# A change to a kernel

A Trainium2 kernel in raw Bass. Each change is traced through the code before it is run; then its result is given, and at the end why.

## The inputs

From the reference program:

~~~python
D_MODEL = 2048
BATCH = 1
SEQ = 256
DEPTH = 1
CONV_CH = 1024
CONV_K = 31
N_HEADS = 8
QK_NOPE = 128
QK_ROPE = 64
V_HEAD = 128
QK_HEAD = QK_NOPE + QK_ROPE
Q_LORA = 768
KV_LORA = 512
ATTN_CH = N_HEADS * V_HEAD
MIX_WIDTH = CONV_CH + ATTN_CH
IN_COLS = 2 * CONV_CH + Q_LORA + KV_LORA + QK_ROPE
ROPE_THETA = 10000.0
Q_BLOCK = 128
D_FF = ((8 * D_MODEL // 3 + 255) // 256) * 256
EPS = 1e-6
POOL_WIDTH = D_MODEL // 2
POOL_WINDOWS = (2, 4, 8, 16)
POOL_GROUP = POOL_WIDTH // len(POOL_WINDOWS)
LRU_WIDTH = D_MODEL // 2
LRU_HEADS = 8
LRU_HEAD_DIM = LRU_WIDTH // LRU_HEADS
CONV_WIDTH = 4
LRU_C = 8.0
MIX_WIDTH_2 = POOL_WIDTH + LRU_WIDTH
IN_PROJ_WIDTH = POOL_WIDTH + 2 * LRU_WIDTH
PEER_HEADS = 8
PEER_N_KEYS = 128
PEER_N_EXPERTS = PEER_N_KEYS * PEER_N_KEYS
PEER_D_KEY = 256
PEER_HALF = PEER_D_KEY // 2
PEER_TOPK = 16
PEER_CHUNK = 128
_drawn_inputs = setup_inputs
def setup_inputs(seed=0):
    out = dict(first_inputs(seed))
    for name, value in second_inputs(seed + 1).items():
        if name != "x":
            out[name + "_2"] = value
    return out
def setup_inputs(seed=0):
    import zlib
    import numpy as np
    out = dict(_drawn_inputs(seed))
    spreads = {}
    factors = {'conv_ln_b': 3.154,
     'norm1_g_2': 3.928,
     'pool_b_2': 7.617,
     'pool_scale_2': 18.987,
     'conv_b_2': 12.506,
     'gate_a_b_2': 64.0,
     'gate_x_b_2': 50.406,
     'norm2_g_2': 30.272,
     'norm_f_g_2': 7.851}
    for name, (base, spread) in spreads.items():
        noise = np.random.default_rng([zlib.crc32(name.encode()), seed]).standard_normal(out[name].shape)
        drawn = base * np.exp(spread * noise) if base else spread * noise
        out[name] = __import__('jax').numpy.asarray(drawn.astype(out[name].dtype))
    for name, factor in factors.items():
        out[name] = (out[name] * factor).astype(out[name].dtype)
    return out
~~~

## The kernel

This version passes the check below. Parts that the changes do not touch are left out, as marked.

~~~python
from contextlib import ExitStack
import numpy as np
import concourse.bass as bass
from concourse import mybir
ALU = mybir.AluOpType
ACT = mybir.ActivationFunctionType
AX = mybir.AxisListType
F32 = mybir.dt.float32
F32R = mybir.dt.float32r
I32 = mybir.dt.int32
U32 = mybir.dt.uint32
P = 128
S = 256
TT = S // P
D = 2048
DT = D // P
# ... lines 17 to 34 left out
PH = 8
# ... lines 36 to 59 left out
ROWS_AT = {0: range(2), 2: range(2, 4), 8: range(4, 6), 20: range(6, 7), 24: range(7, 9), 31: range(9, 11), 37: range(11, 13),
           43: range(13, ROWS_ALL)}
ROWS_FREE = {2: 1, 8: 2, 20: 4, 24: 5, 31: 6, 37: 7, 43: PH}
def row_buffers():
    before, uses, count, plan = {}, {}, {}, []
    ring, base = [], 0
    for j, what in enumerate(ROW_ORDER):
        if j in ROWS_AT:
            turn = (j - base) % len(ring) if ring else 0
            ring, base = [*ROWS_AT[j], *ring[turn:], *ring[:turn]], j
        b = ring[(j - base) % len(ring)]
# ... lines 71 to 74 left out
        before[b] = (user, count[user])
    return plan
ROW_PLAN = row_buffers()
RING = 4
UNIT = 2048
KU = 8
# ... lines 81 to 83 left out
def unit_plan():
# ... lines 85 to 91 left out
    for name, n, split in seq:
        unit[name], piece[name], plain[name] = len(free), n_piece, n_plain
        for _ in range(n):
            loads.append({"uq": 4}.get(name, 1) + (loads[-RING] if len(loads) >= RING else 0))
# ... lines 96 to 111 left out
PARAM_TILES = (
    (("pre_mix_norm", 16), ("q_norm", 6), ("kv_norm", 4), ("conv_b", 8), ("conv_ln_g", 8), ("conv_ln_b", 8),
# ... lines 114 to 119 left out
def param_columns():
    at, col = {}, 0
    for tile in PARAM_TILES:
        for name, rows in tile:
            at[name] = col
            col += rows
    return at, col
def build(nc, A, out):
    PC, NPARAM = param_columns()
    with ExitStack() as ctx:
# ... lines 130 to 134 left out
        for name, words in (("raw", RING * UNIT), ("whi", 4 * 1024), ("wlo", 4 * 1024), ("xhi", DT * S), ("xlo", DT * S),
                            ("res", DT * S), ("tmp", DT * S), ("mix", DT * S), ("arena", 10240), ("rest", 4736), ("spare", 960)):
# ... lines 137 to 140 left out
        raw = sb("raw", "raw", 0, [P, RING, UNIT])
        whi = sb("whi", "whi", 0, [P, 4, KU, P], F32R)
        wlo = sb("wlo", "wlo", 0, [P, 4, KU, P], F32R)
        x_split = sb("x_split", "xhi", 0, [P, DT, 2, S], F32R)
        xhi, xlo = x_split[:, :, 0, :], x_split[:, :, 1, :]
        res = sb("res", "res", 0, [P, DT, S])
        tmp = sb("tmp", "tmp", 0, [P, DT, S])
        mix = sb("mix", "mix", 0, [P, DT, S])
# ... lines 149 to 174 left out
        conv_a = sb("conv_a", "arena", 0, [P, CT, S])
        conv_u = sb("conv_u", "arena", 2048, [P, CT, CPAD + S])
        q_lat = sb("q_lat", "arena", 4336, [P, QLT, S])
        kv_lat = sb("kv_lat", "arena", 5872, [P, KVT, S])
        k_raw = sb("k_raw", "arena", 6896, [P, S])
        sig = sb("sig", "arena", 7152, [P, 2, 2, S])
        sq_ln = sb("sq_ln", "arena", 2048, [P, CT, S])
        rot = sb("rot", "arena", 7152, [P, HEADS // 2, S])
        mean_b = sb("mean_b", "arena", 8176, [P, S])
        angle = sb("angle", "arena", 8432, [P, S])
        cosT = sb("cosT", "arena", 8688, [P, S])
        sinT = sb("sinT", "arena", 8944, [P, S])
        k_pe = sb("k_pe", "arena", 9200, [P, S])
        q_nope = sb("q_nope", "wlo", 2048, [P, HEADS, S])
        q_pe = sb("q_pe", "whi", 3072, [P, HEADS // 2, S])
        k_nope = sb("k_nope", "xlo", 0, [P, HEADS, S])
        v_tok = sb("v_tok", "xlo", 2048, [P, TT, HEADS * VH])
        h_split = sb("h_split", "arena", 0, [P, HCH, 2, S], F32R)
        hhi, hlo = h_split[:, :, 0, :], h_split[:, :, 1, :]
        silu = sb("silu", "arena", 2 * HCH * S, [P, 2, S])
        hid = sb("hid", "arena", 2 * HCH * S + 2 * S, [P, 2, S])
        LPAD = LCONV - 1
        p_u = sb("p_u", "arena", 0, [P, 8, WMAX + S])
        l_x = sb("l_x", "arena", 2176, [P, 8, LPAD + S])
        l_i = sb("l_i", "arena", 2176, [P, 8, S])
        l_gelu = sb("l_gelu", "arena", 4248, [P, 8, S])
        l_xc = sb("l_xc", "arena", 6296, [P, 8, S])
        win = sb("win", "arena", 8344, [P, WMAX + S])
        win2 = sb("win2", "arena", 8616, [P, WMAX + S])
        edge = sb("edge", "arena", 8888, [P, len(POOL_WINDOWS), WMAX])
        p_d = tmp[:, 0:8, :]
        l_m = tmp[:, 8:16, :]
        l_r = mix[:, 8:16, :]
        acc = sb("acc", "arena", 0, [P, TT, D])
# ... lines 209 to 222 stand in the diff
        work = sb("work", "spare", 0, [P, 2, NKEY])
        cand = sb("cand", "spare", 256, [P, TOPK * TOPK])
        cand2 = sb("cand2", "spare", 512, [P, TOPK * TOPK])
        top_v = sb("top_v", "spare", 768, [P, 2, TOPK])
        top_i = sb("top_i", "spare", 800, [P, 2, TOPK], U32)
        top_f = sb("top_f", "spare", 832, [P, 2, TOPK])
        ctop = sb("ctop", "spare", 864, [P, TOPK])
        cpos = sb("cpos", "spare", 880, [P, TOPK], U32)
        cposi = sb("cposi", "spare", 896, [P, 2, TOPK], I32)
        cposf = sb("cposf", "spare", 928, [P, 2, TOPK])
        pl_all = ctx.enter_context(nc.psum_tensor("pl", [P, 2048], F32))
        pg_all = ctx.enter_context(nc.psum_tensor("pg", [P, 2048], F32))
        pl = [pl_all[:, n * 512:(n + 1) * 512] for n in range(4)]
        pg = [pg_all[:, n * 512:(n + 1) * 512] for n in range(4)]
        def parts(pair):
            v = pl_all[:, pair * 1024:(pair + 1) * 1024].rearrange("p (f h s) -> p f h s", f=2, h=2)
            return v[:, :, 0, :], v[:, :, 1, :]
        z_tok = pg_all
        pnorm = pg[3][:, 0:S]
        x_in = [sem(f"x_in{c}") for c in range(4)]
        x_gain = sem("x_gain")
        x_pairs = sem("x_pairs")
        freq_read = sem("freq_read")
        par_in = sem("par_in")
        pos_in = sem("pos_in")
        slot_full = [sem(f"slot_full{n}") for n in range(RING)]
        w_hi = sem("w_hi")
# ... lines 250 to 296 left out
        z_scaled = sem("z_scaled")
# ... lines 298 to 323 left out
        out2_ready = sem("out2_ready")
        out2_added = sem("out2_added")
# ... lines 326 to 369 left out
        def col(name, t=0, n=1):
            return par[:, PC[name] + t:PC[name] + t + n]
        def conv_tap(k, c):
            return col("conv_w_lo", k * CT + c) if k < 16 else col("conv_w_hi", (k - 16) * CT + c)
        def plain(unit, *shape):
            n = int(np.prod(shape))
            v = raw[:, unit % RING, 0:n]
# ... lines 377 to 385 left out
        def _(sp):
            for c in range(4):
                sp.dma_start(res[:, 4 * c:4 * c + 4, :], A["x"][:, 4 * c:4 * c + 4, :]).then_inc(x_in[c], 16)
            sp.dma_start(par[:], A["par"]).then_inc(par_in, 16)
            def slot_free(unit, i=None, step=0):
                if unit < RING:
                    return
                split, count = FREE[unit - RING]
                s = w_lo if split else plain_used
                if i is None:
                    sp.wait_ge(s, count)
                else:
                    sp.wait_ge(s, i * step + (count - step))
            def split_unit(unit, src, k=KU):
                dst = raw[:, unit % RING, 0:k * CG].rearrange("p (k c) -> p k c", k=k)
                sp.dma_start(dst, src).then_inc(slot_full[unit % RING], 16)
            def block_of(w, k0, k, cols, c=CG):
                return w[0, k0 * P:(k0 + k) * P, cols:cols + c].rearrange("(k p) c -> p k c", p=P)
            def group(unit, w, cols):
                for half in range(2):
                    slot_free(unit + half)
                    split_unit(unit + half, block_of(w, half * KU, KU, cols))
            def groups(unit, n, parts, halves_first=False):
                for m in range(4):
                    j, half = (m % 2, m // 2) if halves_first else (m // 2, m % 2)
                    w, cols, step, k0, k = parts[j]
                    slot_free(unit + m)
                    split_unit(unit + m, block_of(w, k0 + half * k, k, cols), k)
                with sp.Fori(1, n) as i:
                    for j, (w, cols, step, k0, k) in enumerate(parts):
                        for half in range(2):
                            u = unit + 2 * j + half
                            slot_free(u + RING, i, 8)
                            src = w[0, (k0 + half * k) * P:(k0 + (half + 1) * k) * P, bass.ds(i * step + cols, CG)]
                            split_unit(u, src.rearrange("(k p) c -> p k c", p=P), k)
            for u in range(UNIT0["kraw"] + 1):
                slot_free(u)
                sp.dma_start(raw[:, u % RING, :], A["w_in"][u]).then_inc(slot_full[u % RING], 16)
                if u == 3:
                    sp.dma_start(angle[:].bitcast(I32), A["positions"].broadcast_to([P, S])).then_inc(pos_in, 16)
            for n in range(HEADS // 2):
                u = UNIT0["ukv"] + n
                c = 2 * (NOPE + VH)
                slot_free(u)
                sp.dma_start(plain(u, KVT, c), block_of(A["w_ukv"], 0, KVT, n * c, c)).then_inc(slot_full[u % RING], 16)
            for m in range(HEADS):
                u, n, half = UNIT0["uq"] + m, m // 2, m % 2
                slot_free(u)
                w = plain(u, QLT // 2, 2 * QK)
                for a in range(2):
                    for at, c, m in ((a * NOPE, 0, NOPE), (2 * NOPE + a * ROPE, NOPE, ROPE)):
                        src = block_of(A["w_uq"], half * QLT // 2, QLT // 2, (2 * n + a) * QK + c, m)
                        sp.dma_start(w[:, :, at:at + m], src).then_inc(slot_full[u % RING], 16)
            groups(UNIT0["out1"], 4, [(A["w_out"], j * CG, 2 * CG, 0, KU) for j in range(2)], True)
            for j, (t0, n) in enumerate(CHUNKS):
                groups(UNIT0[f"gu{j}"], n // 2, [(A[w], t0 * P, CG, 0, KU) for w in ("w_gate", "w_up")], j == 0)
                groups(UNIT0[f"down{j}"], 4, [(A["w_down"], a * CG, 2 * CG, t0, n // 2) for a in range(2)])
            for m in range(4):
                u = UNIT0["in2a"] + m
                slot_free(u)
                split_unit(u, block_of(A["w_in_2"], m // 2 * KU, KU, IN2_COLS[m % 2]))
            for n in range(2, 8):
                group(UNIT0["in2a"] + 2 * n, A["w_in_2"], IN2_COLS[n])
            for n, w in enumerate(("gate_a_w_2", "gate_x_w_2")):
                u = UNIT0["gates"] + n
                slot_free(u)
                sp.dma_start(plain(u, 8, P), A[w][0].rearrange("h p c -> p h c")).then_inc(slot_full[u % RING], 16)
            for n in range(8, 12):
                if n == 11:
                    u = UNIT0["pool"]
                    slot_free(u)
                    sp.dma_start(plain(u, 4, 2, 2 * P), A["pool_w_2"][0].rearrange("g (k p) c -> p g k c", p=P))\
                        .then_inc(slot_full[u % RING], 16)
                group(in2_unit(n), A["w_in_2"], IN2_COLS[n])
            groups(UNIT0["out2"], 4, [(A["w_out_2"], j * CG, 2 * CG, 0, KU) for j in range(2)])
            sp.wait_ge(lru_y, 8)
# ... lines 462 to 470 stand in the diff
                    sp.wait_ge(wq_used, 3)
                sp.dma_start(wq[m][:].rearrange("p k f c -> p (k f c)"), A["peer_wq_2"][m]).then_inc(wq_in[m], 16)
            sp.wait_ge(z_ready, TT)
            sp.dma_start(gain_d[0:1, :], A["norm_f_g_2"].rearrange("(a n) -> a n", a=1)).then_inc(gain_in, 16)
            for t in range(TT):
                for q in range(4):
                    sp.wait_ge(fin_out, 4 * t + q + 1)
                    sp.dma_start(out[0, t * P:(t + 1) * P, q * 512:(q + 1) * 512], acc[:, t, q * 512:(q + 1) * 512])\
                        .then_inc(stored, 16)
            sp.wait_ge(stored, 4 * 16 * TT)
        @block.gpsimd
        def _(pool):
            steps = [0]
            def link(ins):
                steps[0] += 1
                ins.then_inc(const_step, 1)
                pool.wait_ge(const_step, steps[0])
            nc.gpsimd.memset(ones[:], 1.0).then_inc(const_ready, 1)
            link(nc.gpsimd.memset(ident[:], 0.0))
            nc.gpsimd.affine_select(out=ident[:], in_=ident[:], compare_op=ALU.not_equal, fill=1.0, base=0,
                                    pattern=[[-1, P]], channel_multiplier=1).then_inc(const_ready, 1)
            HR = ROPE // 2
            link(nc.gpsimd.memset(rotT[:], 0.0))
            for c in range(0, P, HR):
                second = c // HR % 2
                cols = rotT[:, c:c + HR]
                last = nc.gpsimd.affine_select(out=cols, in_=cols, compare_op=ALU.not_equal, fill=1.0 if second else -1.0,
                                               base=HR - c if second else -HR - c, pattern=[[-1, HR]], channel_multiplier=1)
# ... lines 499 to 512 left out
            for m, name in enumerate(ADDED):
                sq = {"post": mix, "postf": mix}.get(name)
# ... lines 515 to 550 left out
        def _(pe):
# ... lines 552 to 562 left out
            def wide_total(name):
# ... lines 564 to 568 left out
                last = sq_r[:, 1] if name == "n2" else mix[:, 14:16, :]
# ... lines 570 to 572 left out
            def squares(name, g):
# ... lines 574 to 577 left out
                mm(pnorm, ones[:], tmp[:, 2 * g, :], start=(g == 0), stop=False)
                last = mm(pnorm, ones[:], tmp[:, 2 * g + 1, :], start=False, stop=(g == 7))
                if g == 7:
                    last.then_inc(norm_sum, 1)
            def half_group(first, half, banks, xs=x_split, k=KU, i=None, step=0, arriving=None, step_of=4, apart=True, between=None):
                for f in range(2):
# ... lines 584 to 587 left out
                    for t in range(k):
                        w, x = whi[:, n % 4, t, :], half * k + t
# ... lines 590 to 599 left out
                    for t in range(k):
                        last = mm(banks[f][:, 0:S], wlo[:, n % 4, t, :], xs[:, half * k + t, 0, :], start=False,
# ... lines 602 to 609 left out
            def two_groups(piece, arriving, name, apart=True):
                for x in range(KU):
                    if x % 2 == 0:
                        pe.wait_ge(x_lo, SPLITS[arriving] + x // 2 + 1)
                    for q in range(4):
# ... lines 615 to 617 left out
                        w = whi[:, n % 4, x, :]
# ... lines 619 to 627 left out
                for q in range(4):
                    n = piece + q
                    pe.wait_ge(w_lo, n + 1)
                    for x in range(KU):
                        last = mm(pl[q][:, 0:S], wlo[:, n % 4, x, :], x_split[:, x, 0, :], start=False, stop=False,
# ... lines 633 to 644 left out
            for t in range(12):
# ... lines 646 to 649 left out
                last = mm(pnorm, ones[:], tmp[:, t if t < 10 else t + 2, :], start=(t == 0), stop=(t == 11))
# ... lines 651 to 657 left out
            norm_total(NI["kv"], tmp[:, 6:10, :])
# ... lines 659 to 661 left out
            pe.wait_ge(slot_full[u % RING], landed(u))
            pe.wait_ge(in1_ready, 14)
            for t in range(DT):
                last = mm(pl[2][:, 0:S], plain(u, DT, 2 * ROPE)[:, t, :], mix[:, t, :], start=(t == 0), stop=(t == DT - 1))
            last.then_inc(plain_used, 1)
            norm_total(NI["q"], tmp)
            def keys_values(n):
                u = UNIT0["ukv"] + n
                pe.wait_ge(slot_full[u % RING], landed(u))
# ... lines 671 to 681 left out
            def head_queries(n, half):
                u = UNIT0["uq"] + 2 * n + half
                pe.wait_ge(slot_full[u % RING], landed(u))
# ... lines 685 to 734 left out
            prob = tmp[:, 8:12, :].rearrange("p a b -> p (a b)")
            probT = tmp[:, 12:16, :].rearrange("p a b -> p (a b)")
# ... lines 737 to 810 left out
            for n in range(2):
                u = UNIT0["gates"] + n
                pe.wait_ge(slot_full[u % RING], landed(u))
# ... lines 814 to 819 left out
                              start=True, stop=True)
                last.then_inc(gates_done, 1)
            pe.wait_ge(gates_done, 8)
            pe.sem_inc(plain_used, 2)
            layer(PIECE0["in2b"], 1, in2_ready, 8, apart=False)
            pe.wait_ge(in2_ready, 11)
            group(PIECE0["in2b"] + 8, PAIRS[0], apart=False)
            u = UNIT0["pool"]
            pe.wait_ge(slot_full[u % RING], landed(u))
            pe.wait_ge(gates_ready, 16)
            w = plain(u, 4, 2, 2 * P)
            for g in range(4):
                pe.wait_ge(pool_d, 2 * (g + 1))
                if g >= 3:
                    pe.wait_ge(pool_y, 2 * (g - 2))
                for f in range(2):
                    for k in range(2):
                        last = mm(pg[g % 3][:, f * S:(f + 1) * S], w[:, g, k, f * P:(f + 1) * P], p_d[:, 2 * g + k, :],
                                  start=(k == 0), stop=(k == 1))
                last.then_inc(pool_done, 1)
            pe.wait_ge(pool_done, 4)
            pe.sem_inc(plain_used, 1)
            pe.wait_ge(in2_ready, 12)
            group(PIECE0["in2b"] + 12, PAIRS[1], apart=False)
            pe.wait_ge(out2_ready, 1)
            half_group(PIECE0["out2"], 0, PAIRS[0], arriving="out2")
            half_group(PIECE0["out2"] + 2, 1, PAIRS[0], arriving="out2")
            pe.wait_ge(out2_ready, 2)
# ... lines 848 to 854 stand in the diff
                    if half == 0 and tokens[0] == 0:
                        pe.wait_ge(wq_ready, n + 1)
                    w = wq[2 * n + half]
                    pe.wait_ge(wq_in[2 * n + half], 32 if n else 16)
                    for t in range(KU):
                        for f in range(2):
                            first = half == 0 and t == 0 and f == 0 and tokens[0] == 0
                            last = mm(bank[:, f * S + cols:f * S + cols + width], w[:, t, f, :],
                                      mix[:, half * KU + t, cols:cols + width], start=first,
                                      stop=(half == 1 and t == KU - 1), skip_group_check=True)
                    if half == 1:
                        last.then_inc(done, 1)
            def peer_scores(n, tokens=range(TT)):
                if n == 0 and tokens[0] == 0:
                    pe.wait_ge(q0_ready, 1)
                else:
                    pe.wait_ge(wq_ready, n + 3)
                if n >= 2:
                    pe.wait_ge(sc_ready, 2 * (n - 1))
                for t in tokens:
                    for half in range(2):
                        m = 2 * t + half
                        last = mm(pl[2 + n % 2][:, m * P:(m + 1) * P], qh[:, n % 2, half, t * P:(t + 1) * P],
                                  keysT[:, half * PH + n, :], start=True, stop=True)
                last.then_inc(sc_done, 1)
            def token_rows(t):
                pe.wait_ge(norm_inv, NI["n2"] + 1)
                for m in range(4 * t, 4 * t + 4):
                    f4 = m % 4
                    if m == 4:
                        pe.wait_ge(rstd_tok, 1)
                    elif m == 5:
                        pe.wait_ge(sc_ready, 1)
                    elif m >= 6:
                        pe.wait_ge(tok_r, m - 1)
                    bank = pg[f4] if t == 0 else pl[3 - m % 2]
                    for f in range(4):
                        last = nc.tensor.transpose(bank[:, f * P:(f + 1) * P],
# ... lines 893 to 898 stand in the diff
            for t in range(TT):
                last = nc.tensor.transpose(pl[3][:, t * P:(t + 1) * P], rstd[:, t * P:(t + 1) * P], ident[:])
            last.then_inc(rstd_T, 1)
            token_rows(0)
            token_rows(1)
            queries(0, tokens=(1,))
            queries(1)
            pe.wait_ge(tok_r, 8)
            peer_scores(0, (1,))
            peer_scores(1)
            for n in range(2, PH):
                queries(n)
                if n > 2:
                    peer_scores(n - 1)
            peer_scores(PH - 1)
            def add_row(t, n, k):
                b, use, at, _ = ROW_PLAN[ROW_AT["v", t, n, k]]
                pe.wait_ge(diag_ready, at)
                pe.wait_ge(row_full[b], 16 * use)
                final = t == 1 and (n, k) == (PH - 1, TOPK - 1)
                before_final = t == 1 and (n, k) == (PH - 1, TOPK - 3)
                for q in (0, 1, 2) if final else (3, 0, 1, 2):
                    last = mm(pl[q], diag[:, (at - 1) % 4, :], row[b][:, q * 512:(q + 1) * 512],
                              start=(t == 1 and n == 0 and k == 0),
                              stop=(final or t == 0 and (n, k) == (PH - 1, TOPK - 1) or before_final and q == 3),
                              skip_group_check=True)
                    if final or before_final and q == 3:
                        last.then_inc(last_added, 1)
# ... lines 927 to 948 left out
        def _(act):
            activation = nc.scalar.activation
            def copy(o, i):
                return nc.scalar.activation(o, i, ACT.Copy)
# ... lines 953 to 966 left out
            def weights_hi(unit, piece, k=KU, i=None, step=0, halves=(0, 1), after=None, parts=(0, 1)):
                for half in halves:
                    u = unit + half
                    act.wait_ge(slot_full[u % RING], landed(u) if i is None else i * (2 * step) + landed(u))
                    w = raw[:, u % RING, 0:k * CG].rearrange("p (k f c) -> p k f c", k=k, f=2)
                    for f in parts:
                        n = piece + 2 * half + f
                        if after:
                            act.wait_ge(hi_used, after)
                        elif n >= 4:
                            act.wait_ge(piece_used, n - 3 if i is None else i * step + (n - 3))
                        copy(whi[:, n % 4, 0:k, :], w[:, :, f, :]).then_inc(w_hi, 1)
            def input_hi(ready, gain, unit, piece, after):
                def square(t):
                    activation(tmp[:, t:t + 2, :], res[:, t:t + 2, :], ACT.Square).then_inc(norm_sq, 1)
                for t in range(0, DT, 2):
                    if t >= 12:
                        weights_hi(unit, piece, halves=(0,), after=after, parts=(t // 2 - 6,))
                    act.wait_ge(ready, t // 2 + 1)
                    activation(xhi[:, t, :], res[:, t, :], ACT.Copy, scale=col(gain, t))
                    activation(xhi[:, t + 1, :], res[:, t + 1, :], ACT.Copy, scale=col(gain, t + 1)).then_inc(x_hi, 1)
                    if t < 12:
                        square(t)
                weights_hi(unit, piece, halves=(1,), after=after, parts=(0,))
                square(12)
                square(14)
                weights_hi(unit, piece, halves=(1,), after=after, parts=(1,))
            for c in range(4):
# ... lines 995 to 1000 stand in the diff
                act.wait_ge(norm_out, t + 2)
                copy(xhi[:, t:t + 2, :], mix[:, t:t + 2, :]).then_inc(x_hi, 1)
                if t == 6:
                    weights_hi(UNIT0["in1"], PIECE0["in1"], halves=(0,), parts=(1,))
            weights_hi(UNIT0["in1"], PIECE0["in1"], halves=(1,))
            def in1_out(g):
                act.wait_ge(piece_used, PIECE0["in1"] + 4 * (g + 1))
                a, b = PAIRS[g % 2]
                if g < 8:
                    j = g // 2
                    if g % 2 == 0:
                        dst, fn = conv_a[:, 2 * j:2 * j + 2, :], ACT.Copy
                    else:
                        dst, fn = sig[:, j % 2], ACT.Sigmoid
                        if j >= 2:
                            act.wait_ge(u_ready, j - 1)
                else:
                    j = g - 8
                    dst, fn = (kv_lat[:, 2 * j:2 * j + 2, :] if j < 2 else q_lat[:, 2 * j - 4:2 * j - 2, :]), ACT.Copy
                activation(dst[:, 0, :], a[:, 0:S], fn)
                activation(dst[:, 1, :], b[:, 0:S], fn).then_inc(in1_ready, 1)
            PAIRS = (pl[0:2], pl[2:4])
            for g in range(1, len(IN1_COLS)):
                weights_hi(UNIT0["in1"] + 2 * g, PIECE0["in1"] + 4 * g)
                in1_out(g - 1)
                if g == 2:
                    act.wait_ge(freq_done, 1)
                    copy(small[:, 32:33], pg[0][:, 0:1]).then_inc(freq_read, 1)
                if g == 10:
                    act.wait_ge(in1_ready, 12)
                    norm_squares(NI["kv"], kv_lat, tmp[:, 6:10, :])
                if g == 11:
# ... lines 1033 to 1035 left out
                    activation(cosT[:], cosT[:], ACT.Sin, bias=halfpi[:], scale=-1.0).then_inc(trig_ready, 1)
# ... lines 1037 to 1039 left out
            norm_squares(NI["q"], q_lat, tmp)
# ... lines 1041 to 1058 left out
            score = tmp[:, 0:4, :].rearrange("p a b -> p (a b)")
            prob = tmp[:, 8:12, :].rearrange("p a b -> p (a b)")
            probT = tmp[:, 12:16, :].rearrange("p a b -> p (a b)")
# ... lines 1062 to 1076 left out
            def outputs(hd):
                act.wait_ge(o_done, hd + 1)
                copy(mix[:, 8 + hd, :], pg[1 + hd % 2][:, 0:S]).then_inc(o_ready, 1)
            def conv_out(tiles):
                for c in tiles:
                    activation(mix[:, c, :], conv_a[:, c, :], ACT.Silu, bias=col("conv_ln_b", c)).then_inc(conv_silu, 1)
            def out1_hi(t):
                copy(xhi[:, t:t + 2, :], mix[:, t:t + 2, :]).then_inc(x_hi, 1)
# ... lines 1085 to 1098 left out
            norm_squares(NI["conv"], mix, conv_a)
# ... lines 1100 to 1105 left out
            activation(sq_ln[:, 0:4, :], mix[:, 8:12, :], ACT.Square).then_inc(norm_sq, 1)
# ... lines 1107 to 1125 left out
            activation(sq_ln[:, 4:8, :], mix[:, 12:16, :], ACT.Square).then_inc(norm_sq, 1)
            weights_hi(u + 2, pc + 4, halves=(0,))
            norm_root(NI["attn"])
            for t in range(8, DT, 2):
# ... lines 1130 to 1132 left out
            def gains(a, name, norm, g, i=None):
                done = sq_count(NI[norm], g)
                act.wait_ge(norm_sq, done if i is None else i * 2 + done)
                for f in range(2):
                    t = 2 * g + f
                    if i is None:
                        d, gain = a[:, t, :], col(name, t)
# ... lines 1140 to 1142 left out
                    last = activation(d, d, ACT.Copy, scale=gain)
# ... lines 1144 to 1161 left out
            layer("out1", 4, out1_copied, out1_ready, tmp, mix, lambda: weights_hi(UNIT0["gu0"], PIECE0["gu0"], halves=(0,)))
# ... lines 1163 to 1166 left out
            for c, (t0, n) in enumerate(CHUNKS):
# ... lines 1168 to 1192 left out
                def down_squares(g, i=None):
# ... lines 1194 to 1196 left out
                    activation(two_tiles(mix, g, i), two_tiles(tmp, g, i), ACT.Square).then_inc(norm_sq, 1)
                    gains(tmp, "post_ffn_norm", "postf", g, i)
# ... lines 1199 to 1212 left out
            activation(small[:, 0:8], small[:, 0:8], ACT.Exp, scale=-1.0).then_inc(lam_exp, 1)
# ... lines 1214 to 1223 left out
            for hd in range(8):
# ... lines 1225 to 1227 left out
                activation(l_r[:, hd, :], pg[hd % 3][:, 0:S], ACT.Sigmoid, bias=col("gate_a_b_2", hd)).then_inc(gates_ready, 1)
                activation(l_i[:, hd, :], pg[hd % 3][:, S:2 * S], ACT.Sigmoid, bias=col("gate_x_b_2", hd)).then_inc(gates_ready, 1)
# ... lines 1230 to 1233 left out
            for hd in range(8):
                activation(l_m[:, hd, :], l_r[:, hd, :], ACT.Tanh, scale=small[:, 16 + hd:17 + hd]).then_inc(decay, 1)
            act.wait_ge(decay, 8)
            for hd in range(8):
                activation(l_r[:, hd, :], l_r[:, hd, :], ACT.Exp, scale=small[:, 8 + hd:9 + hd]).then_inc(decay, 1)
# ... lines 1239 to 1247 left out
            for t in range(0, DT, 4):
                act.wait_ge(*((pool_y, t + 4) if t < 8 else (lru_y, t - 4)))
                copy(xhi[:, t:t + 4, :], mix[:, t:t + 4, :]).then_inc(x_hi, 1)
# ... lines 1251 to 1253 left out
            def query_squares(g, i=None):
                act.wait_ge(z_scaled, g + 1 if i is None else i * 2 + (g + 1))
# ... lines 1256 to 1258 left out
                activation(sq_r[:, g % 2], two_tiles(res, g, i), ACT.Square).then_inc(norm_sq, 1)
# ... lines 1260 to 1285 left out
            def gate_exp(t, n):
                act.wait_ge(sel_max, t * PH + n + 1)
                at = t * HROWS + n * TOPK
                g = gate[:, at:at + TOPK]
                activation(g, g, ACT.Exp, scale=small[:, 56 + t:57 + t]).then_inc(sel_exp, 1)
            def gelu_dots(pair):
                act.wait_ge(dot_done, (pair + 1) * 2 * TOPK)
                d = dots[:, pair * 2 * TOPK:(pair + 1) * 2 * TOPK]
                activation(d, d, ACT.Gelu_apprx_tanh).then_inc(act_ready, 1)
            def weight_matrix(t, n, k):
                at = ROW_PLAN[ROW_AT["v", t, n, k]][2]
                if k <= 1:
                    act.wait_ge(weight_ready, t * PH // 2 + n // 2 + 1)
                if at > 4:
                    act.wait_ge(row_added, at - 4)
                c = t * HROWS + n * TOPK + k
                activation(diag[:, (at - 1) % 4, :], ident[:], ACT.Copy, scale=dots[:, c:c + 1]).then_inc(diag_ready, 1)
            def final_root(t):
                act.wait_ge(fin_inv, t + 1)
                activation(small[:, 36 + t:37 + t], small[:, 34 + t:35 + t], ACT.Sqrt).then_inc(fin_rstd, 1)
            query_copy(0, (0,), q0_done, q0_ready)
            score_copy(0, (0,))
            act.wait_ge(rstd_T, 1)
            copy(small[:, 56:56 + TT], pl[3][:, 0:TT * P].rearrange("p (t c) -> p t c", t=TT)[:, :, 0]).then_inc(rstd_tok, 1)
            for m in range(8):
                act.wait_ge(tok_T, m + 1)
                t, f4 = m // 4, m % 4
                copy(acc[:, t, f4 * 512:(f4 + 1) * 512], pg[f4] if t == 0 else pl[3 - m % 2]).then_inc(tok_r, 1)
            query_copy(0, (1,))
            query_copy(1)
            score_copy(0, (1,))
            score_copy(1)
            query_copy(2)
            for n in range(3, PH):
                query_copy(n)
# ... lines 1321 to 1335 stand in the diff
                t, n = divmod(i - LAG, PH)
# ... lines 1337 to 1343 stand in the diff
            for m, q in enumerate((3, 0, 1, 2)):
                act.wait_ge(y_ready, m + 2)
                activation(pl[q], acc[:, 1, q * 512:(q + 1) * 512], ACT.Square, accum_out=small[:, 40 + q:41 + q])\
                    .then_inc(fin_sq, 1)
            final_root(1)
        @block.vector
        def _(dve):
            V = nc.vector
            steps = [0]
            def link(ins):
                steps[0] += 1
                ins.then_inc(dve_step, 1)
                dve.wait_ge(dve_step, steps[0])
            def norm_inverse(n, d):
                dve.wait_ge(norm_sum, n + 1)
                link(V.tensor_scalar(meansq[:], pnorm, 1.0 / d, EPS, ALU.mult, ALU.add))
                if n:
                    dve.wait_ge(norm_rstd, n)
                V.reciprocal(invms[:], meansq[:]).then_inc(norm_inv, 1)
            def norm_scale(n, d):
                norm_inverse(n, d)
                dve.wait_ge(norm_rstd, n + 1)
            def norm_finish(n, src, gain, dst, d):
                norm_scale(n, d)
                for t in range(NORMS[n][1]):
                    V.scalar_tensor_tensor(dst[:, t, :], src[:, t, :], col(gain, t), rstd[:], ALU.mult, ALU.mult)\
                        .then_inc(norm_out, 1)
            def weights_lo(unit, piece, k=KU, i=None, step=0, between=None, halves=(0, 1), early=False, parts=(0, 1)):
                for half in halves:
                    u = unit + half
                    w = raw[:, u % RING, 0:k * CG].rearrange("p (k f c) -> p k f c", k=k, f=2)
                    for f in parts:
                        n = piece + 2 * half + f
                        dve.wait_ge(w_hi, n + 1 if i is None else i * step + (n + 1))
                        if early:
                            dve.wait_ge(piece_used, n - 3)
                        V.tensor_tensor(wlo[:, n % 4, 0:k, :], w[:, :, f, :], whi[:, n % 4, 0:k, :].bitcast(F32), ALU.subtract)\
                            .then_inc(w_lo, 1)
                        if between:
                            between()
            def input_lo(name, src, tiles=range(0, DT, 4)):
                for t in tiles:
                    dve.wait_ge(x_hi, SPLITS[name] + t // 4 + 1)
                    V.tensor_tensor(xlo[:, t:t + 4, :], src[:, t:t + 4, :], xhi[:, t:t + 4, :].bitcast(F32), ALU.subtract)\
                        .then_inc(x_lo, 1)
            TURN = 2 * np.pi
            T1 = 6.28125
            T2 = float(np.float32(np.round((TURN - T1) * 2.0 ** 21) / 2.0 ** 21))
            T3 = float(np.float32(TURN - T1 - T2))
            MAGIC = 1.5 * 2.0 ** 23
            a_ = angle[:]
            s_ = sinT[:]
            c_ = cosT[:]
            for s, n in ((out2_ready, 2), (wq_ready, 2), (in2_ready, 2), (down_ready, 2), (in1_ready, 2), (out1_ready, 2),
                         (gate_scaled, 1), (mul_ready, 1), (hid_lo, 1)):
                dve.sem_inc(s, n)
            V.memset(conv_u[:, :, 0:CPAD], 0.0)
            for c in (2, 3):
                dve.wait_ge(norm_sq, c + 1)
# ... lines 1403 to 1415 stand in the diff
                        .then_inc(norm_out, 2)
                if t:
                    f = slice(t - 2, t)
                    dve.wait_ge(x_hi, SPLITS["in1"] + t // 2)
                    V.tensor_tensor(xlo[:, f, :], mix[:, f, :], xhi[:, f, :].bitcast(F32), ALU.subtract).then_inc(x_lo, 1)
                if t in (8, 12):
                    weights_lo(UNIT0["in1"], PIECE0["in1"], halves=(0,), parts=(t // 4 - 2,))
            weights_lo(UNIT0["in1"], PIECE0["in1"], halves=(1,))
            taps = []
            n_taps = [0]
            def add_taps(n):
                for k, c in taps[n_taps[0]:n_taps[0] + n]:
                    u = conv_u[:, c, k:k + S]
                    if k == 0:
                        ins = V.tensor_scalar(conv_a[:, c, :], u, conv_tap(0, c), col("conv_b", c), ALU.mult, ALU.add)
                    else:
                        dve.wait_ge(conv_step, n_taps[0] - 1)
                        ins = V.scalar_tensor_tensor(conv_a[:, c, :], u, conv_tap(k, c), conv_a[:, c, :], ALU.mult, ALU.add)
                    ins.then_inc(conv_step, 1)
                    n_taps[0] += 1
            def trig():
                dve.wait_ge(pos_in, 16)
                dve.wait_ge(freq_read, 1)
                link(V.tensor_copy(c_, a_.bitcast(I32)))
                link(V.tensor_scalar(a_, c_, small[:, 32:33], None, ALU.mult))
                link(V.tensor_scalar(s_, a_, 1.0 / TURN, None, ALU.mult))
                link(V.tensor_scalar(s_, s_, MAGIC, None, ALU.add))
                link(V.tensor_scalar(s_, s_, MAGIC, None, ALU.subtract))
# ... lines 1444 to 1481 left out
            score = tmp[:, 0:4, :].rearrange("p a b -> p (a b)")
            prob = tmp[:, 8:12, :].rearrange("p a b -> p (a b)")
# ... lines 1484 to 1507 left out
            def finish(n, src, gain):
                dve.wait_ge(norm_rstd, n + 1)
                for t in range(CT):
                    V.scalar_tensor_tensor(src[:, t, :], src[:, t, :], col(gain, t), rstd[:], ALU.mult, ALU.mult).then_inc(norm_out, 1)
            def out1_lo(t):
                dve.wait_ge(x_hi, SPLITS["out1"] + t // 2 + 1)
                V.tensor_tensor(xlo[:, t:t + 2, :], mix[:, t:t + 2, :], xhi[:, t:t + 2, :].bitcast(F32), ALU.subtract)\
# ... lines 1515 to 1532 left out
            finish(NI["conv"], mix, "conv_out_norm")
# ... lines 1534 to 1547 left out
            for t in range(8, DT + 2, 2):
                if t < DT:
                    for f in (t, t + 1):
                        V.scalar_tensor_tensor(mix[:, f, :], mix[:, f, :], col("attn_out_norm", f - 8), rstd[:], ALU.mult, ALU.mult)\
# ... lines 1552 to 1571 left out
            def residual(n, ready, next_gain, name, unit, piece, turn):
                dve.wait_ge(gained, 8 * turn)
                norm_scale(n, D)
                for k in range(9):
                    if k < 8:
                        f = slice(2 * k, 2 * k + 2)
                        V.tensor_tensor(tmp[:, f, :], tmp[:, f, :], rstd[:].unsqueeze(1).broadcast_to([P, 2, S]), ALU.mult)\
                            .then_inc(norm_out, 2)
                        dve.wait_ge(norm_out, tiles_before(n) + 2 * k + 2)
                        V.tensor_tensor(res[:, f, :], res[:, f, :], tmp[:, f, :], ALU.add).then_inc(ready, 1)
                    if k == 8:
                        weights_lo(unit + 2, piece + 4, halves=(0,), early=True, parts=(0,))
                    if k:
                        dve.wait_ge(x_hi, SPLITS[name] + k)
                        for t in (2 * k - 2, 2 * k - 1):
                            last = V.scalar_tensor_tensor(xlo[:, t, :], res[:, t, :], col(next_gain, t), xhi[:, t, :].bitcast(F32),
# ... lines 1588 to 1591 left out
            layer("out1", 4, out1_copied, out1_ready, tmp)
# ... lines 1593 to 1595 left out
            for c, (t0, n) in enumerate(CHUNKS):
# ... lines 1597 to 1628 left out
                if c == 0:
                    norm_scale(NI["ffn"], D)
# ... lines 1631 to 1641 left out
                def down_out(g, i=None):
                    dve.wait_ge(piece_used, pd + 4 * (g + 1) if i is None else i * 8 + (pd + 4 * (g + 1)))
                    d = two_tiles(tmp, g, i)
# ... lines 1645 to 1662 left out
            lam = col("lru_lambda_2", 0, 8)
# ... lines 1664 to 1681 left out
            norm_scale(NI["n1"], D)
# ... lines 1683 to 1699 left out
            def short_conv(c):
                dve.wait_ge(in2_ready, 2 + c // 2 + 1)
                for k in range(LCONV):
                    src, wk = l_x[:, c, k:k + S], col("conv_w_2", k * 8 + c)
                    if k == 0:
                        ins = V.tensor_scalar(l_xc[:, c, :], src, wk, col("conv_b_2", c), ALU.mult, ALU.add)
# ... lines 1706 to 1746 left out
            for g in range(4):
                dve.wait_ge(pool_done, g + 1)
                for f in range(2):
                    t = 2 * g + f
                    V.tensor_scalar(mix[:, t, :], pg[g % 3][:, f * S:(f + 1) * S], col("pool_b_2", t), col("pool_scale_2", t),
# ... lines 1752 to 1756 left out
            for q in range(2):
                input_lo("out2", mix, (4 * q,))
                for hd in range(4 * q, 4 * q + 4):
                    if hd % 2 == 0:
                        dve.wait_ge(gelu_ready, hd // 2 + 1)
                    V.tensor_tensor(mix[:, 8 + hd, :], l_xc[:, hd, :], l_gelu[:, hd, :], ALU.mult).then_inc(lru_y, 1)
            input_lo("out2", mix, (8, 12))
# ... lines 1764 to 1766 left out
            def out2_out(g, i=None):
                dve.wait_ge(piece_used, pc + 4 * (g + 1) if i is None else i * 8 + (pc + 4 * (g + 1)))
                r = two_tiles(res, g, i)
# ... lines 1770 to 1776 left out
                V.tensor_tensor(two_tiles(mix, g, i), two_tiles(res, g, i), gains.unsqueeze(2).broadcast_to([P, 2, S]), ALU.mult)\
                    .then_inc(z_scaled, 1)
# ... lines 1779 to 1786 left out
            norm_scale(NI["n2"], D)
# ... lines 1788 to 1859 left out
            def final_scale(t):
                link(V.tensor_scalar(small[:, 34 + t:35 + t], small[:, 32 + t:33 + t], 1.0 / D, EPS, ALU.mult, ALU.add))
# ... lines 1862 to 1947 left out
def laid_out(inputs):
# ... lines 1949 to 1951 left out
    a["x"] = a["x"][0].T.reshape(DT, P, S).transpose(1, 0, 2)
# ... lines 1953 to 1955 left out
    units = [block(w, half * KU, KU, c, CG).reshape(P, UNIT) for c in IN1_COLS for half in range(2)]
    k = block(w, 0, DT, 2 * CONV_CH + (QLT + KVT) * P, ROPE)
    units.append(np.concatenate([k, k], 2).reshape(P, UNIT))
    a["w_in"] = np.stack(units)
    w = a["peer_wq_2"][0]
    a["peer_wq_2"] = np.stack([block(w, m % 2 * KU, KU, m // 2 * CG, CG).reshape(P, UNIT) for m in range(2 * PH)])
    a["peer_keys_2"] = np.concatenate([a[name][0].transpose(2, 0, 1) for name in ("peer_keys1_2", "peer_keys2_2")], 1)
    return a
def kernel(**inputs):
# ... lines 1965 to 1973 left out
    out = nc.dram_tensor("out", (1, S, D), F32, kind="ExternalOutput").ap()
# ... lines 1975 to 1977 left out
~~~

## The check

Each version is built for the chip and then run in the instruction-level simulator with its race detector on. The run must end, and the outputs must be finite and agree with the reference within bounds. A version can fail by a data race, a semaphore race, a deadlock, NaN or inf, wrong values, a read of memory that it has not written, or a refusal by the build. The simulator fills memory that was never written with NaN and refuses most reads of bytes that still belong to an earlier tile.

## Change 1, to the kernel above

~~~diff
--- before.py
+++ after.py
@@ -209,14 +209,14 @@
         keysT = sb("keysT", "tmp", 0, [P, 2 * PH, NKEY])
         gain_d = sb("gain_d", "arena", TT * D + 2 * PH * NKEY, [P, D])
         W0 = UNIT0["out2"] + 16
-        homes = [("res", 0), ("res", D)] + [("raw", (W0 + m) % RING * UNIT) for m in range(4)]
-        homes += [("whi", 0), ("whi", D), ("wlo", 0), ("xlo", 0), ("xlo", D), ("wlo", D), ("tmp", D)]
-        homes += [("arena", 2 * D), ("arena", 4 * D), ("mix", 0), ("mix", D)]
+        ring = [("raw", (W0 + m) % RING * UNIT) for m in range(4)]
+        homes = [("res", 0), ("res", D), ("tmp", D), ("arena", 2 * D), ("arena", 4 * D), ring[0]]
+        homes += [("whi", 0), ("whi", D), ("wlo", 0), ("xlo", 0), ("xlo", D), ("wlo", D), ring[1]]
+        homes += [ring[2], ring[3], ("mix", 0), ("mix", D)]
         row = [sb(f"row{n}", region, start, [P, D]) for n, (region, start) in enumerate(homes)]
         diag = sb("diag", "rest", sq_sum_at, [P, 4, P])
-        wq_homes = [("raw", (W0 + m) % RING * UNIT) for m in range(4)]
-        wq_homes += [("tmp", D), ("arena", 2 * D), ("arena", 4 * D), ("whi", 0), ("whi", D), ("wlo", 0)]
-        wq_homes += [("xlo", 0), ("xlo", D), ("wlo", D), *wq_homes[4:7]]
+        wq_homes = [("tmp", D), ("arena", 2 * D), ("arena", 4 * D), *ring, ("whi", 0), ("whi", D), ("wlo", 0)]
+        wq_homes += [("xlo", 0), ("xlo", D), ("wlo", D), *ring[1:]]
         wq = [sb(f"wq{m}", region, start, [P, KU, 2, P]) for m, (region, start) in enumerate(wq_homes)]
         qh = sq_r
         sc = [sb(f"sc{t}", "xhi", t * 2 * PH * NKEY, [P, PH, 2, NKEY]) for t in range(TT)]
@@ -462,9 +462,9 @@
             sp.dma_start(gain_d[:], A["norm2_g_2"].broadcast_to([P, D])).then_inc(zgain_in, 16)
             sp.wait_ge(pool_done, 4)
             sp.dma_start(keysT[:], A["peer_keys_2"]).then_inc(keys_in, 16)
-            for m in (4, 5, 6, 0, 1, 2, 3, 7, 8, 9, 10, 11, 12, 13, 14):
-                if m < 4:
-                    slot_free(W0 + m)
+            for m in range(15):
+                if 3 <= m < 7:
+                    slot_free(W0 + m - 3)
                 elif m == 7:
                     sp.wait_ge(piece_used, PIECE0["out2"] + 32)
                 elif m >= 13:
@@ -848,7 +848,7 @@
             group(PIECE0["out2"] + 4, PAIRS[1])
             layer(PIECE0["out2"], 4, out2_ready, first=1)
             pe.wait_ge(keys_in, 16)
-            pe.wait_ge(z_scaled, 8)
+            pe.wait_ge(z_scaled, 7)
             def queries(n, halves=(0, 1), tokens=range(TT), done=wq_used):
                 bank, cols, width = pl[n % 2], tokens[0] * P, len(tokens) * P
                 for half in halves:
@@ -893,6 +893,7 @@
                                                    res[:, f4 * 4 + f, t * P:(t + 1) * P], ident[:])
                     last.then_inc(tok_T, 1)
             queries(0, (0,), (0,), q0_done)
+            pe.wait_ge(z_scaled, 8)
             wide_total("n2")
             queries(0, (1,), (0,), q0_done)
             peer_scores(0, (0,))
@@ -995,6 +996,8 @@
                 act.wait_ge(x_in[c], 16)
                 activation(tmp[:, 4 * c:4 * c + 4, :], res[:, 4 * c:4 * c + 4, :], ACT.Square).then_inc(norm_sq, 1)
             act.wait_ge(par_in, 16)
+            for f in range(8, DT):
+                activation(mix[:, f, :], res[:, f, :], ACT.Copy, scale=col("pre_mix_norm", f)).then_inc(x_gain, 1)
             weights_hi(UNIT0["in1"], PIECE0["in1"], halves=(0,), parts=(0,))
             norm_root(NI["x"])
             for t in range(0, DT, 2):
@@ -1321,15 +1324,19 @@
                 if n == 3:
                     late_query_weights(15)
                 score_copy(n - 1)
+                if n == 5:
+                    gate_exp(0, 0)
+                    gate_exp(0, 1)
+                if n == 6:
+                    gelu_dots(0)
             score_copy(PH - 1)
-            gate_exp(0, 0)
             for i in range(2 * PH + LAG):
                 if i == PH + LAG:
                     act.wait_ge(row_added, HROWS)
                     copy(acc[:, 0, :], pl_all[:]).then_inc(y_ready, 1)
                     act.wait_ge(y_ready, 1)
                     activation(pl_all[:], acc[:, 0, :], ACT.Square, accum_out=small[:, 32:33]).then_inc(fin_sq, 1)
-                if i % 2 == 0 and 2 <= i <= 2 * PH:
+                if i % 2 == 0 and 4 <= i <= 2 * PH:
                     gelu_dots(i // 2 - 1)
                 if i == 2 * PH:
                     activation(small[:, 60:61], halfpi[:], ACT.Sqrt)
@@ -1337,7 +1344,7 @@
                 for k in range(TOPK):
                     if i >= LAG and row_user("v", t, n, k) == "add":
                         weight_matrix(t, n, k)
-                    if k == 9 and i + 1 < 2 * PH:
+                    if k == 9 and 2 <= i + 1 < 2 * PH:
                         gate_exp(*divmod(i + 1, PH))
                     if k == 7 and i == PH + LAG:
                         final_root(0)
@@ -1403,13 +1410,13 @@
                 a = 4 * c
                 V.tensor_tensor(tmp[:, a:a + 2, :], tmp[:, a:a + 2, :], tmp[:, a + 2:a + 4, :], ALU.add).then_inc(x_pairs, 1)
             dve.wait_ge(par_in, 16)
-            for c in range(4):
+            for c in range(2):
                 f = slice(4 * c, 4 * c + 4)
                 dve.wait_ge(x_in[c], 16)
                 V.tensor_tensor(mix[:, f, :], res[:, f, :], col("pre_mix_norm", 4 * c, 4).unsqueeze(2).broadcast_to([P, 4, S]), ALU.mult)\
                     .then_inc(x_gain, 1)
             norm_scale(NI["x"], D)
-            dve.wait_ge(x_gain, 4)
+            dve.wait_ge(x_gain, 10)
             for t in range(0, DT + 2, 2):
                 if t < DT:
                     V.tensor_tensor(mix[:, t:t + 2, :], mix[:, t:t + 2, :], rstd[:].unsqueeze(1).broadcast_to([P, 2, S]), ALU.mult)\
~~~

### Trace

1. The diff in order:
 - `homes` and `wq_homes` are permuted over raw, tmp, arena, whi, wlo and xlo. `ROWS_AT` and `ROWS_FREE` stay.
 - SP loads wq in order 0..14, with `slot_free(W0 + m - 3)` for m = 3..6.
 - PE's `z_scaled` wait falls from 8 to 7, and a wait for 8 is added before `wide_total("n2")`.
 - ACT scales mix tiles 8..15 and increments `x_gain` eight times.
 - ACT runs `gate_exp(0,0)` and `gate_exp(0,1)` at n == 5 and `gelu_dots(0)` at n == 6. The later copies are removed.
 - DVE scales only two blocks of mix and waits for `x_gain` 10.

2. The wq homes, new: 0 tmpD, 1 arena2D, 2 arena4D, 3..6 ring0..3, 7 whi0, 8 whiD, 9 wlo0, 10 xlo0, 11 xloD, 12 wloD, 13..15 ring1..3. Does a reload overwrite live weights? wq13 replaces wq4 and wq14 replaces wq5, both read by `queries(2)`. `wq_used` counts queries(0,(1,)) = 1, queries(1) = 2, queries(2) = 3, and SP does `sp.wait_ge(wq_used, 3)` for m >= 13. wq15 replaces wq6, read by queries(3). In the old layout 15 also shared wq6's bytes, so the index relation that `late_query_weights(15)` must respect is the same. Its body is left out.

3. SP trips. m = 0, 1, 2 go to tmpD, arena2D and arena4D straight after `lru_y` 8 and `pool_done` 4. The old first trips m = 4, 5, 6 went to exactly those regions. l_m, l_xc and l_gelu are finished by `lru_y` 8; p_d is finished by `pool_done`. Arena2D is words 4096..6143 and gain_d starts at 4096 + 2048 = 6144, so they do not meet. m = 3 goes to ring0 with `slot_free(W0)`, and m = 6 to ring3 with `slot_free(W0 + 3)`, which match the slots. m = 7 on whi0 keeps its `piece_used` wait. `queries(0)` now needs the earliest loads, so no load waits on a query that follows it.

4. Do the rows still wait for the right weights? Rows 2, 3 are tmpD, arena2D = wq0, wq1, and `ROWS_FREE[2]` is 1. Rows 4, 5 are arena4D, ring0 = wq2, wq3, with 2 at j = 8. Row 6 is whi0 = wq7, with 4. Rows 7, 8 are wq8, wq9, with 5. Rows 9, 10 are wq10, wq11, with 6. Rows 11, 12 are wloD, ring1 = wq12, wq13, with 7. Rows 13, 14 are ring2, ring3 = wq14, wq15, with 8. Rows 15, 16 are mix, last read by queries(7), also 8. Every last reader is covered. Each region is 2048 words long, as a row needs.

5. The wait for 7. The first query reads half 0, mix tiles 0..7, written by groups 0..3. It writes pl[0]. Groups alternate over PAIRS, so group 6 used pl[0:2] and group 7 uses pl[2:4]. `z_scaled` 7 follows group 6's product from res, which itself needs the evacuation of pl[0:2]. The lines between are left out, but the product depends on them. DVE may still be reading pl[2] or pl[3] for group 7: other banks, so the Trainium skill's PSUM collision rule (per bank and quadrant) is not touched. `start=True` on pl[0] clears bits of that bank only.

6. Half 1 reads tiles 8..15 and `peer_scores(0, (0,))` writes pl[2]. Both stand after `pe.wait_ge(z_scaled, 8)`. The wait cannot block: DVE's group 7 needs only PE matmuls already issued and ACT work that does not wait on the query.

7. ACT's gain. `res` tiles 8..15 arrive with x_in[2] and x_in[3], and ACT has waited for all four in the loop above. `act.wait_ge(par_in, 16)` precedes the read of col. Copy with a [P,1] scale is the form `input_hi` already uses, legal for ScalarE. The increments are 8 from ACT and 2 from DVE, 10 in total, and DVE waits for 10 before multiplying mix in place. Only the complete set can meet that. DVE no longer waits for x_in[2], x_in[3] here, but `x_gain` 10 carries the order from ACT.

8. Could that wait lock? ACT's eight instructions stand before `norm_root(NI["x"])` and need nothing from DVE. DVE reaches `norm_scale` and then the wait. No cycle. Values are the same product.

9. gate_exp early. At n == 5 ACT has done score_copy(4), so scores for heads 0 and 1 exist and `sel_max` 2 can be reached if DVE selects in head order. The scale small[:,56] came from ACT's own copy; PE waits `rstd_tok` before transpose m = 4 and ACT waits `tok_T` 5 after it, so that read is ordered. The remaining gate_exps start at i + 1 = 2, so none is lost or doubled.

10. `gelu_dots(0)` at n == 6 waits for `dot_done` 32. Does this hold up what it waits for? The 32 u rows need at most `ROWS_FREE[31]` = 6 queries, and query_copy(6) has already seen queries(6). Even queries(7) can run: it needs `wq_ready` 8, given by query_copy(5). In `ROW_ORDER` the v rows come after the 32 u rows, so no row reuse among these waits on PE's adds. PE's peer_scores(6) needs `sc_ready` 10, given by score_copy(4).

11. A remaining doubt: earlier, gate_exp(0,2) at i = 1, k = 9 came before gelu_dots(0) at i = 2; now it comes after. If DVE waited for `sel_exp` 3 before finishing the dots of head 1, ACT and DVE would lock. DVE's lines 1788 to 1859 and beyond are left out, so nothing printed shows such a wait. The exponentials are needed for the weights, not the dots. Pairs 1..7 are issued at i = 4..16, each once.

12. Weighing. All printed counts agree: the home permutation matches the unchanged tables, the banks are apart, and 8 + 2 = 10. The riskiest new access is the first query's write to pl[0] while group 7 drains, closed by `pe.wait_ge(z_scaled, 7)` and the pairing of banks. The residual risk is a deadlock at the early `gelu_dots(0)`. The forecast is a pass.

Verdict before the run: it passes the check (chance of passing: 77 in 100).

### Result

The version passed the check. It also gave the right result on a Trainium2 chip.

## Why change 1 passed

A near version failed with a data race:

~~~text
PsumBankConflict: PSUM bank conflict (core 0): PE WRITE(pl) and the earlier DVE READ(pl) both use PSUM bank 0, partitions 0-31, and nothing orders them: the earlier instruction is DVE instruction #1369 and engine PE is only synchronized with DVE instructions through #1367.
Prior Instruction I-13133 : DVE TensorTensor wait:S[out2_added]>=R[DVE_tmp_13130] out=[dt.float32@res_53_set:R[DVE_tmp_13128][[4096, 128], [1, 512]]] in=[dt.float32@res_53_set:R[DVE_tmp_13128][[4096, 128], [1, 512]], dt.float32@pl_set+256:[[2048, 128], [512, 2], [1, 256]]] op=AluOpType.add  update:S[out2_ready]++1
[cut]
~~~

From that version to this one:

~~~diff
--- before.py
+++ after.py
@@ -849,5 +849,5 @@
             layer(PIECE0["out2"], 4, out2_ready, first=1)
             pe.wait_ge(keys_in, 16)
-            pe.wait_ge(z_scaled, 4)
+            pe.wait_ge(z_scaled, 7)
             def queries(n, halves=(0, 1), tokens=range(TT), done=wq_used):
                 bank, cols, width = pl[n % 2], tokens[0] * P, len(tokens) * P
~~~

The easiest place to break was PE's first query. Change 1 lowers the wait from 8 to 7, while `queries(0, (0,), (0,), q0_done)` writes pl[0].

Its data needs less. Half 0 reads mix tiles 0..7, written by groups 0..3, so 4 would cover the operands. The bank needs more: the out2 groups alternate over `PAIRS`, and group 6 drains from pl[0:2].

The near version waited for only 4. Its message names a DVE TensorTensor that adds from `pl_set+256:[[2048, 128], [512, 2], [1, 256]]`, the upper halves of banks 0 and 1, with `update:S[out2_ready]++1`. PE was synchronized with DVE only through #1367, and the read is #1369. That read is likely group 6's, since group 4's had to be over before group 6 could fill the same pair.

At `z_scaled` 7, group 6's product has been made from res after that add. Group 7 may still be draining, but from pl[2:4]. The second wait, for 8, precedes query half 1 and the write of `peer_scores(0, (0,))` to pl[2].

The deciding rule comes from the skill page on PSUM and from the message: two engines may not use one bank in the same quadrant unordered. The pairing of banks comes from the code.

The trace in hindsight. The forecast was right. Step 5 decided it: it separated the mix tiles that the query reads from the bank that it writes, and tied 7 to group 6. Steps 2, 5, 9, 10 and 11 rested partly on left-out lines: the body of `late_query_weights`, the lines between group 6's add and its product, DVE's head order, the row order and `sc_ready` increments, and DVE's waits on `sel_exp`. The pass settles the doubt about a deadlock at the early `gelu_dots(0)`, in the simulator and in the chip run.

To carry over. When a wait ahead of a matmul is lowered, find the count that its operands need and, separately, the count at which the last reader of its destination PSUM bank is done; the wait must cover the larger of the two, unless another wait ahead of the matmul already covers what it leaves out.
